# A change to a kernel

A Trainium2 kernel in Tile. Each change is traced through the code before it is run; then its result is given, and at the end why.

## The inputs

From the reference program:

~~~python
D_MODEL = 1024
BATCH = 1
SEQ = 512
DEPTH = 2
CONV_WIDTH = 31
RET_HEADS = 4
RET_QK_DIM = D_MODEL
RET_V_DIM = 2 * D_MODEL
RET_HEAD_QK = RET_QK_DIM // RET_HEADS
RET_HEAD_V = RET_V_DIM // RET_HEADS
RET_CHUNK = 128
ROPE_BASE = 10000.0
FFN_DIM = 2816
FFN_CONV_WIDTH = 3
N_MIXERS = 2
N_CONV_LAYERS = (DEPTH + 1) // 2
N_RET_LAYERS = DEPTH // 2
EPS = 1e-6
kernel_name = "hybrid_conformer_conv_retnet_convffn"
_drawn_inputs = setup_inputs
def setup_inputs(seed: int = 0) -> dict:
    key = jax.random.key(seed)
    ks = jax.random.split(key, 20)
    D, F = D_MODEL, FFN_DIM
    na, nb = N_CONV_LAYERS, N_RET_LAYERS
    def nrm(k, shape, scale):
        return jax.random.normal(k, shape, dtype=jnp.float32) * scale
    ret_in = 2 * RET_QK_DIM + 2 * RET_V_DIM
    return {
        "x": nrm(ks[0], (BATCH, SEQ, D), 1.0),
        "positions": jnp.broadcast_to(jnp.arange(SEQ, dtype=jnp.int32)[None, :], (BATCH, SEQ)),
        "conv_w_in": nrm(ks[1], (na, D, 2 * D), D ** -0.5),
        "conv_dw_w": nrm(ks[2], (na, CONV_WIDTH, D), CONV_WIDTH ** -0.5),
        "conv_dw_b": nrm(ks[3], (na, D), 0.01),
        "conv_ln_g": 1.0 + nrm(ks[4], (na, D), 0.01),
        "conv_ln_b": nrm(ks[5], (na, D), 0.01),
        "conv_w_out": nrm(ks[6], (na, D, D), D ** -0.5),
        "ret_w_in": nrm(ks[7], (nb, D, ret_in), D ** -0.5),
        "ret_gn_g": 1.0 + nrm(ks[8], (nb, RET_V_DIM), 0.01),
        "ret_w_out": nrm(ks[9], (nb, RET_V_DIM, D), RET_V_DIM ** -0.5),
        "ffn_w_in": nrm(ks[10], (DEPTH, D, 2 * F), D ** -0.5),
        "ffn_dw_w": nrm(ks[11], (DEPTH, FFN_CONV_WIDTH, F), FFN_CONV_WIDTH ** -0.5),
        "ffn_dw_b": nrm(ks[12], (DEPTH, F), 0.01),
        "ffn_w_out": nrm(ks[13], (DEPTH, F, D), F ** -0.5),
        "norm_mix_g": 1.0 + nrm(ks[14], (DEPTH, D), 0.01),
        "norm_ffn_g": 1.0 + nrm(ks[15], (DEPTH, D), 0.01),
        "final_g": 1.0 + nrm(ks[16], (D,), 0.01),
    }
def setup_inputs(seed=0):
    import zlib
    import numpy as np
    out = dict(_drawn_inputs(seed))
    spreads = {}
    factors = {'conv_dw_b': 3.586,
     'conv_ln_g': 6.156,
     'conv_ln_b': 6.655,
     'ret_gn_g': 8.0,
     'ffn_dw_b': 7.971,
     'norm_mix_g': 4.522,
     'norm_ffn_g': 5.243,
     'final_g': 5.711}
    for name, (base, spread) in spreads.items():
        noise = np.random.default_rng([zlib.crc32(name.encode()), seed]).standard_normal(out[name].shape)
        drawn = base * np.exp(spread * noise) if base else spread * noise
        out[name] = __import__('jax').numpy.asarray(drawn.astype(out[name].dtype))
    for name, factor in factors.items():
        out[name] = (out[name] * factor).astype(out[name].dtype)
    return out
~~~

## The kernel

This version passes the check below. Parts that the changes do not touch are left out, as marked.

~~~python
from contextlib import ExitStack, nullcontext
import numpy as np
import concourse.bass as bass
import concourse.tile as tile
from concourse import mybir
from concourse._compat import with_exitstack
F32 = mybir.dt.float32
F32R = mybir.dt.float32r
I32 = mybir.dt.int32
AF = mybir.ActivationFunctionType
ALU = mybir.AluOpType
PSUM = bass.MemoryType.PSUM
P = 128
D = 1024
S = 512
KD = D // P
NTB = S // P
CW = 31
H = 4
DK = 256
DV = 512
F = 2816
NF = F // P
EPS = 1e-6
GROUPS = [[(0, 8, False), (8, 14, True), (14, 22, True)], [(0, 6, False), (6, 12, True), (12, 18, True), (18, 22, True)]]
N_WARM = 12
ON_PE = (3, 4, 6, 7)
PHASED = (6, 7)
N_PL = 10
SEQ = ("m0 m1 m2 b3 b4 t0 m3 t1 m4 t2 m5 p3 b6 m6 t5 p4 b7 s m7 c0 c1 c2 p6 c3 c4 c5 c6 h p7 qa e7a w5 ua qb e7b")
SEQ_OUT = {0: "va", 6: "ub vb"}
ON_DVE = 3
SHIFT = (0, 1)
PH = 4
WIDE = 64
ACC = (0, 1, 2, 3, 4, 5, 6)
HALF = {"": (0, S), "a": (0, S // 2), "b": (S // 2, S)}
PAD = CW - 1
NSH = 9
GC = P // PH
NM = NSH * PH * GC
COLS = {"mg": 16, "fg": 16, "dwb": 8, "lng": 8, "lnb": 8, "taps": CW * KD, "dwp": PH * len(PHASED), "fw0": 4 * NF, "fw1": 4 * NF}
N_COLS = sum(COLS.values())
N_CONV = 12
def _out_chunks(f0, f1, small_first):
    n = f1 - f0
    first = n % 4 if small_first and n % 4 else min(4, n)
    sizes = [first] + [4] * ((n - first) // 4) + ([(n - first) % 4] if (n - first) % 4 else [])
    return [(sum(sizes[:i]), m) for i, m in enumerate(sizes)]
def _chunks():
    out, blocks, pairs = [], [], []
    def cols(w, l, r0, nk, *ranges, apart=False):
        out.append((w, l, r0, nk, ranges, apart))
    for c in range(2):
        cols("conv_w_in", 0, 0, 8, (c * P, P), (D + c * P, P))
    for c in range(1, 4):
        cols("conv_w_in", 0, 0, 8, (D + 256 * c, 256))
        cols("conv_w_in", 0, 0, 8, (256 * c, 256))
    for g in range(2):
        for kc in range(2):
            cols("conv_w_out", 0, 512 * kc, 4, (512 * g, 512))
    def ffn(l):
        for f0, f1, by_blocks in GROUPS[l]:
            for f in range(f0, f1, 2):
                if by_blocks:
                    pairs.append(len(out))
                    for kc in range(2):
                        cols("ffn_w_in", l, 512 * kc, 4, (f * P, 256), (F + f * P, 256), apart=True)
                else:
                    cols("ffn_w_in", l, 0, 8, (f * P, 256))
                    cols("ffn_w_in", l, 0, 8, (F + f * P, 256))
            for g in range(2):
                for k0, kn in _out_chunks(f0, f1, l == 1 and f1 == NF and g == 1):
                    cols("ffn_w_out", l, (f0 + k0) * P, kn, (512 * g, 512))
    def qk(h):
        for part in range(2):
            cols("ret_w_in", 0, 0, 8, (D * part + DK * h, DK))
    def vg(h, part):
        for kc in range(2):
            cols("ret_w_in", 0, 512 * kc, 4, (2 * D + 2 * D * part + DV * h, DV))
    def vg_blocks(h):
        blocks.append(len(out))
        for kc, part in ((0, 0), (0, 1), (1, 1), (1, 0)):
            cols("ret_w_in", 0, 512 * kc, 4, (2 * D + 2 * D * part + DV * h, DV))
    def ro(h, groups=(0, 1)):
        for g in groups:
            cols("ret_w_out", 0, DV * h, 4, (512 * g, 512))
    ffn(0)
    qk(0)
    vg(0, 0)
    vg(0, 1)
    for h in range(1, H):
# ... lines 93 to 99 left out
LINE = 256
MAGIC = 12582912.0
TWO_PI = float(np.float32(6.283185))
def inv_two_pi_parts():
    v = 0x28BE60DB9391054A7F09D5F47D4D377036D8A5664F10E4107F9458EAF7AEF158
    parts, shift = [], 256
    for i in range(4):
        w = (v >> (shift - 18 - 16 * i)) & (0x3FFFF if i == 0 else 0xFFFF)
        parts.append(float(w) * 2.0 ** (-18 - 16 * i))
    return parts
@with_exitstack
def trunk(ctx, tc, xt_d, positions, ret_gn_g, final_g, weights_d, cols_d, mats_d, ident_d, decay_d, invf_d, out):
    nc = tc.nc
    pe, act, dve, pool = nc.tensor, nc.scalar, nc.vector, nc.gpsimd
    cp = ctx.enter_context(tc.tile_pool(name="cp", bufs=1))
    wp = ctx.enter_context(tc.tile_pool(name="wp", bufs=1))
    xp = ctx.enter_context(tc.tile_pool(name="xp", bufs=1))
    sp = ctx.enter_context(tc.tile_pool(name="sp", bufs=4))
    pp = ctx.enter_context(tc.tile_pool(name="pp", bufs=8, space=PSUM))
    xp8 = ctx.enter_context(tc.tile_pool(name="xp8", bufs=8))
    conv_scope = ExitStack()
    sp.tile([P, 3 * LINE // 16], F32, tag="pad", bufs=1, name="pad")
    cv = conv_scope.enter_context(tc.tile_pool(name="cv", reuse_waits="tile", bufs=2))
    def psum(name):
        return pp.tile([P, S], F32, tag="ps", name=name)
    def keep_warm(n):
        ps = psum(f"warm{len(warm)}")
        warm.append(ps)
        for _ in range(n):
            pe.matmul(ps[:, :P], ones, ones, start=True, stop=True)
    warm = []
    def pe_in_order():
        return tc.issue_after(next(i for i in reversed(nc.cur_bb.bb.instructions) if i.engine == mybir.EngineType.PE))
# ... lines 133 to 144 left out
    def load_weights(i, ends=None):
        nk, ncol = descs[i]
        raw = wp.tile([P, 2048], F32, tag="wr", bufs=4, name=f"wr{i}")
        raws[i] = raw
        ends = ends or [nk * ncol]
        for o, e in zip([0] + ends, ends):
            with tc.issue_after(behind[i]) if i in behind else nullcontext():
                latest[2] = nc.sync.dma_start(raw[:, o:e], weights_d[i, :, o:e])
            yield
    def split_weights(i, ends=None, unit=None):
        if i not in raws:
            next(load_weights(i))
        yield from split_raw(raws.pop(i), i, i if unit is None else unit, ends)
    def split_raw(raw, i, unit, ends=None):
# ... lines 159 to 161 left out
        def at(k, c0, c1):
            o = (k % per) * ncol
            return his[k // per][:, o + c0:o + c1], los[k // per][:, o + c0:o + c1]
        for s in range(0, nk * ncol, 1024):
            hi = wp.tile([P, 1024], F32R, tag="wh", bufs=4, name=f"wh{unit}_{s}")
            lo = wp.tile([P, 1024], F32R, tag="wl", bufs=4, name=f"wl{unit}_{s}")
# ... lines 168 to 180 left out
    FACTORS = ((0, None), (0, 1), (0, 2), (3, None), (1, 2), (0, 3), (2, None))
    def emit_weights(unit):
        i, n = units[unit]
        if i in pairs:
            for _ in split_raw(pair_factor(i, n), i, unit):
                pass
            return
        if n is None:
            for _ in split_weights(i, unit=unit):
                pass
            return
        if n == 0:
            for j in range(4):
                next(load_weights(i + j))
        to, add = FACTORS[n]
# ... lines 196 to 203 left out
        for _ in split_raw(raw, i, unit):
            pass
    sum_pool = [None]
    def prepare_pair(i):
        for j in (i, i + 1):
            next(load_weights(j))
        w = raws[i, "sum"] = sum_pool[0].tile([P, 1024], F32, tag="ws", bufs=1, name=f"ws{i}")
        dve.tensor_tensor(out=w, in0=raws[i][:, :1024], in1=raws[i][:, 1024:], op=ALU.add)
        pool.dma_start(raws[i][:, 1024:], weights_d[i + 1, :, 1024:], accum_op=ALU.add)
    def pair_factor(i, n):
        for j in (i, i + 2) if n == 3 else (i,):
            if j in pairs and j not in raws:
                prepare_pair(j)
        w11, w12, w = raws[i][:, :1024], raws[i][:, 1024:], raws[i, "sum"]
        w21, w22 = raws[i + 1][:, :1024], raws[i + 1][:, 1024:]
        if n == 1:
            pool.dma_start(w11, w12, accum_op=ALU.add)
        if n == 2:
            pool.dma_start(w21, w11, accum_op=ALU.add)
        return (w11, w21, w, w11, w12, w21, w22)[n]
    def weights_ahead(n):
        while state["emitted"] < min(state["used"] + n, len(units)):
            emit_weights(state["emitted"])
            state["emitted"] += 1
    def weights(ahead=1):
        i = state["used"]
        weights_ahead(1 + ahead)
        state["used"] += 1
        return ready.pop(i)
    def mm3(ps, wh, wl, xh, xl, first, last, **check):
        pe.matmul(ps, wh, xh, start=first, stop=False, **check)
        pe.matmul(ps, wl, xh, start=False, stop=False, **check)
        pe.matmul(ps, wh, xl, start=False, stop=last, **check)
    def mm3_all(pss, ws, xh, xl, first, last):
        for ps, (wh, wl) in zip(pss, ws):
            pe.matmul(ps, wh, xh, start=first, stop=False)
        for ps, (wh, wl) in zip(pss, ws):
            pe.matmul(ps, wl, xh, start=False, stop=False)
        for ps, (wh, wl) in zip(pss, ws):
            pe.matmul(ps, wh, xl, start=False, stop=last)
    ones = cp.tile([P, P], F32, name="ones")
    pool.memset(ones, 1.0)
    keep_warm(N_WARM)
    minus_half = cp.tile([P, NTB], F32, name="minus_half")
    pool.memset(minus_half, -0.5)
    ident = cp.tile([P, P], F32, name="ident")
    prm = cp.tile([P, N_COLS], F32, name="prm")
# ... lines 251 to 257 left out
    N_FIRST = COLS["mg"]
    by_phase = cp.tile([P, PH, WIDE // PH], F32, name="by_phase")
# ... lines 260 to 262 left out
    xs_all = cp.tile([P, KD, S], F32, name="xT")
    xT = [xs_all[:, k, :] for k in range(KD)]
    def rsqrt_small(v, n, name):
        p = v.shape[0]
        y = sp.tile([P, 8], F32, tag="rq_y", name=name + "y")[:p, :n]
        pool.tensor_tensor(out=y, in0=v, in1=minus_half[:p, :n], op=ALU.pow)
        return y
    class Rstd:
        def __init__(self, name):
            self.name = name
        def stats(self, acc):
            name = self.name
            ps = psum(name + "s")
            for tb in range(NTB):
                pe.transpose(ps[:, tb * P:(tb + 1) * P], acc[:, tb * P:(tb + 1) * P], ident)
            v = sp.tile([P, NTB], F32, tag="rs_v", name=name + "v")
            dve.tensor_reduce(out=v, in_=ps.rearrange("p (t f) -> p t f", f=P), axis=mybir.AxisListType.X, op=ALU.add)
            dve.tensor_scalar(out=v, in0=v, scalar1=1.0 / D, scalar2=EPS, op0=ALU.mult, op1=ALU.add)
            self.r = rsqrt_small(v, NTB, name)
        def bcast(self, eng=dve):
            name = self.name
            dg = xp.tile([P, NTB, P], F32, tag="nsq", bufs=2, name=name + "d")
            self.diag = eng.tensor_tensor(out=dg, in0=ident[:, None, :].to_broadcast([P, NTB, P]),
                                          in1=self.r[:, :, None].to_broadcast([P, NTB, P]), op=ALU.mult).ins
            pb = psum(name + "b")
            pe.matmul(pb, ones, dg.rearrange("p t f -> p (t f)"), start=True, stop=True)
            self.rb = xp.tile([P, S], F32, tag="rbc", bufs=2, name=name + "r")
            act.copy(self.rb, pb)
    def split(src, name, tags, hp, gain=None):
        hi = hp.tile([P, S], F32R, tag=tags[0], name=name + "h")
        lo = hp.tile([P, S], F32R, tag=tags[1], name=name + "l")
        if gain is None:
            to_hi, to_lo = (t.rearrange("p (a n) -> p a n", n=src.shape[2]) if len(src.shape) > 2 else t for t in (hi, lo))
            latest[0] = act.copy(to_hi, src)
            latest[1] = dve.tensor_tensor(out=to_lo, in0=src, in1=to_hi.bitcast(F32), op=ALU.subtract)
        else:
            latest[0] = act.activation(hi, src, AF.Copy, scale=gain)
            latest[1] = dve.scalar_tensor_tensor(out=lo, in0=src, scalar=gain, in1=hi.bitcast(F32), op0=ALU.mult, op1=ALU.subtract)
        return hi, lo
    class Norm(Rstd):
        def __init__(self, gain, name):
            super().__init__(name)
            self.gain, self.xs = gain, []
            self.acc = xp.tile([P, S], F32, tag="nacc", bufs=1, name=name + "acc")
        def split(self, k):
            self.xs.append(split(xT[k], f"{self.name}x{k}", ("xh", "xl"), xp8, self.gain[:, k:k + 1]))
        def square(self, k):
            square_into(self.acc, xT[k], k, self.name)
        def add(self, k):
            self.split(k)
            self.square(k)
        def stats(self):
            super().stats(self.acc)
    def square_into(acc, src, k, name):
        if k == 0:
            act.activation(acc, src, AF.Square)
        else:
            sq = xp.tile([P, S], F32, tag="nsq", bufs=2, name=f"{name}sq{k}")
            act.activation(sq, src, AF.Square)
            (pool if k < KD - 1 else dve).tensor_tensor(out=acc, in0=acc, in1=sq, op=ALU.add)
    QB = 32
    def blocks(t):
        return t.rearrange("p (a b q) -> p a b q", a=NTB, q=QB)
    def by_quarter(t):
        return t.rearrange("p (b a q) -> p a b q", a=NTB, q=QB)
    def quarters(dst, src, *engs):
        for p in range(P // QB):
            for c in range(P // QB):
                engs[c % len(engs)].dma_start(dst[c * QB:(c + 1) * QB, :, p, :], src[p * QB:(p + 1) * QB, c, :, :])
# ... lines 332 to 364 left out
    cos = cp.tile([P, S], F32, name="cos")
    sin = cp.tile([P, S], F32, name="sin")
    def rotary_tables(rp):
        homes = [("rbc", 2, xp), ("nacc", 1, xp), ("nsq", 2, xp), ("nsq", 2, xp), ("r0", 1, rp), ("r1", 1, rp)]
        prod, near, turn, *c = (p_.tile([P, S], F32, tag=tag, bufs=n, name=f"rot{j}") for j, (tag, n, p_) in enumerate(homes))
        posi, ang = prod.bitcast(I32), near
        invf = cp.tile([P, 1], F32, name="invf")
        with tc.issue_after(latest[0].ins):
            act.dma_start(posi, positions.partition_broadcast(P))
            act.dma_start(invf, invf_d)
        pool.tensor_copy(ang, posi)
        pool.tensor_scalar(out=ang, in0=ang, scalar1=invf, scalar2=None, op0=ALU.mult)
        q = inv_two_pi_parts()
        def turns(dst, src):
            dve.tensor_scalar(out=near, in0=src, scalar1=MAGIC, scalar2=-MAGIC, op0=ALU.add, op1=ALU.add)
            return dve.tensor_tensor(out=dst, in0=src, in1=near, op=ALU.subtract)
        yield
        with tc.issue_after(latest[1].ins):
            for j in range(2):
                dve.tensor_scalar(out=c[j].bitcast(I32), in0=ang.bitcast(I32), scalar1=-65536, scalar2=None,
                                  op0=ALU.bitwise_and)
                dve.tensor_tensor(out=c[2] if j else ang, in0=ang, in1=c[j], op=ALU.subtract)
        yield
        terms = [(j, i) for j, parts in ((0, 4), (1, 3), (2, 3)) for i in reversed(range(parts))]
        for m, (j, i) in enumerate(terms):
            with tc.issue_after(latest[1].ins):
                dve.tensor_scalar(out=prod, in0=c[j], scalar1=q[i], scalar2=None, op0=ALU.mult)
                if (i, j) == (0, 0):
                    turns(prod, prod)
                turns(prod if m else turn, prod)
                if m:
                    dve.tensor_tensor(out=turn, in0=turn, in1=prod, op=ALU.add)
            yield
        with tc.issue_after(latest[1].ins):
            turns(turn, turn)
            dve.tensor_scalar(out=prod, in0=turn, scalar1=0.25, scalar2=None, op0=ALU.add)
            turns(prod, prod)
        act.activation(sin, turn, AF.Sin, scale=TWO_PI)
        act.activation(cos, prod, AF.Sin, scale=TWO_PI)
    ss0 = sp.tile([P, 1], F32, tag="ss0", bufs=1, name="ss0")
    with conv_scope:
# ... lines 406 to 423 left out
        for k in range(KD):
# ... lines 425 to 431 left out
            for j in range(k - 3, k - 1 if k < KD - 1 else KD):
                sq = late if j == 0 else xp.tile([P, S], F32, tag="rbc" if j > 5 else "nsq", bufs=2, name=f"n0sq{j}")
# ... lines 434 to 440 left out
        for k in range(KD):
            for i in range(2):
                with pe_in_order():
                    mm3_all(first[2 * i:2 * i + 2], [ws[i](k, j * P, (j + 1) * P) for j in range(2)], *x0[k], k == 0,
                            k == KD - 1)
                hook = {(6, 0): n0.stats, (7, 0): n0.bcast}.get((k, i))
                if hook:
                    with pe_in_order():
# ... lines 449 to 451 left out
        def tap(t, k):
            r = t * KD + k
            return at_col["taps"][:, r:r + 1]
        cs, hps, pls = {}, {}, {}
        sh4 = cv.tile([P, P], F32, tag="sh4", bufs=1, name="sh4")
        shift = cv.tile([P, S], F32, tag="shift", bufs=1, name="shift")
        def conv_mm(i, half, which, w, o):
            t0, t1 = HALF[half]
            ps = psum(f"c{which}{i}{half}")[:, :t1 - t0]
            for k in range(KD):
                xh, xl = x0[k]
                mm3(ps, *w(k, o, o + P), xh[:, t0:t1], xl[:, t0:t1], k == 0, k == KD - 1)
            return ps
        mats, phs, gate, gates, taps_end = {}, {}, [None, None], [0], [None]
        def conv_mats(i, _):
            m = cv.tile([P, PH, NM], F32, tag="cmat", bufs=2, name=f"cmat{i}")
            with tc.issue_after(latest[2].ins):
                nc.sync.dma_start(m, mats_d[ON_PE.index(i)])
            mats[i] = [m[:, g].rearrange("p (s q) -> p s q", s=NSH) for g in range(PH)]
        def conv_gated(out, i, half, pg, pa):
            rb = n0.rb
            g = cv.tile([P, S], F32, tag="cgr", bufs=3, name=f"cgr{i}{half}")
            dve.tensor_tensor(out=g, in0=pg, in1=rb, op=ALU.mult)
            act.activation(g, g, AF.Sigmoid)
            g_ins = pool.tensor_tensor(out=g, in0=g, in1=rb, op=ALU.mult).ins
            if i == KD - 1:
                gate.append(g_ins)
            gates[0] += half != "b"
            if len(out.shape) > 2:
                pa, g = (t.rearrange("c (a p) -> c a p", p=PH) for t in (pa, g))
            gate[1] = dve.tensor_tensor(out=out, in0=pa, in1=g, op=ALU.mult).ins
        def conv_phases_in(i, half, pg, pa):
            a0, a1 = (t // PH for t in HALF[half])
            hq = cv.tile([P, PH, P], F32, tag="hq", bufs=2, name=f"hq{i}{half}")
            if i not in phs:
                phs[i] = cv.tile([P, PH, NSH - 1 + P], F32, tag="ph", bufs=2, name=f"ph{i}")
                pool.memset(phs[i][:, :, :NSH - 1], 0.0)
            ph = phs[i]
            conv_gated(hq[:, :, a0:a1].rearrange("c p a -> c a p"), i, half, pg, pa)
            for p in range(PH):
                nc.sync.dma_start(ph[p * GC:(p + 1) * GC, :, NSH - 1 + a0:NSH - 1 + a1], hq[:, p, a0:a1])
        def conv_phases(i, _):
# ... lines 494 to 499 left out
            if i in PHASED:
                yd = cv.tile([P, PH, P], F32, tag="hq", bufs=2, name=f"yd{i}")
                cs[i] = cv.tile([P, PH, P], F32, tag="cs", bufs=8, name=f"cs{i}")
# ... lines 503 to 509 left out
            else:
                cs[i] = cv.tile([P, S], F32, tag="cs", bufs=8, name=f"cs{i}")
                src = cv.tile([P, PH, P], F32, tag="hq", bufs=2, name=f"yb{i}")
                dst = cv.tile([P, PH, P], F32, tag="cgr", bufs=3, name=f"cq{i}")
# ... lines 514 to 520 left out
        def conv_glu(i, half, pg, pa):
            hp = cv.tile([P, PAD + S], F32, tag="hp", bufs=3, name=f"hp{i}")
            pool.memset(hp[:, :PAD], 0.0)
            conv_gated(hp[:, PAD:], i, half, pg, pa)
            hps[i] = hp
        def conv_pool_taps(i):
            hp = hps[i]
            pl = cv.tile([P, S], F32, tag="pla", bufs=2, name=f"pla{i}")
            pls[i] = pl
            for t in range(N_PL):
                if t == 0:
                    act.activation(pl, hp[:, t:t + S], AF.Identity, scale=tap(t, i), bias=dwb[:, i:i + 1])
                else:
                    tm = cv.tile([P, S], F32, tag="plt", bufs=2, name=f"plt{i}_{t}")
                    act.activation(tm, hp[:, t:t + S], AF.Copy, scale=tap(t, i))
                    gate[0] = pool.tensor_tensor(out=pl, in0=pl, in1=tm, op=ALU.add).ins
        def conv_dve_taps(i):
            hp = hps[i]
            a = psum(f"tp{i}")
            for t in range(N_PL, CW):
                if t == N_PL:
                    dve.tensor_scalar(out=a, in0=hp[:, t:t + S], scalar1=tap(t, i), scalar2=None, op0=ALU.mult)
                else:
                    dve.scalar_tensor_tensor(out=a, in0=hp[:, t:t + S], scalar=tap(t, i), in1=a, op0=ALU.mult, op1=ALU.add)
            c = cv.tile([P, S], F32, tag="cs", bufs=8, name=f"cs{i}")
            taps_end[0] = dve.tensor_tensor(out=c, in0=a, in1=pls[i], op=ALU.add).ins
            cs[i] = c
        def step_s(*_):
            ps = psum("cshift")
            for n, i in enumerate(SHIFT):
                pe.matmul(ps, ones, cs[i], start=n == 0, stop=n == len(SHIFT) - 1)
            act.activation(shift, ps, AF.Copy, scale=1.0 / (len(SHIFT) * P))
            for q in range(PH):
                c = slice(q * GC, (q + 1) * GC)
                act.activation(sh4[c], ps[c].rearrange("p (a q) -> p q a", q=PH)[:, q], AF.Copy,
                               scale=1.0 / (len(SHIFT) * P))
        def step_w(n, _):
            ps = psum(f"warm{len(warm)}")
            warm.append(ps)
            h = x0[KD - 1][0]
            for _ in range(n):
                pe.matmul(ps, h[:, :P], h, start=True, stop=True)
        sums, part, yds, added, cuts = {}, {}, {}, [None], []
        def of_half(half):
            return slice(*(t // PH for t in HALF[half]))
        def step_c(i, _):
# ... lines 567 to 578 left out
            sq = xp.tile([P, S], F32, tag="nsq", bufs=2, name=f"lnsq{i}")
            act.activation(sq, c, AF.Square)
            ahead = yds[PHASED[0]][1] if PHASED[0] in yds else None
            for which, t in (("d", c), ("q", sq)):
                ps = dst = part[which]
                if i in PHASED:
                    dst = part[which] = cv.tile([P, PAD + S], F32, tag="hp", bufs=3, name="lnf" + which)[:, :S].rearrange(
# ... lines 586 to 594 left out
        def step_h(*_):
            emit_weights(state["emitted"])
            second[0] = split_weights(state["emitted"] + 1)
            split_behind[state["emitted"] + 1, 0] = added[0],
            next(second[0])
            added[0] = latest[1].ins
            state["emitted"] += 2
        second = [None]
        def step_q(_, half):
            sums[half] = psum("ln" + half)[:P // 2].rearrange("p (w q r) -> p w q r", w=2, r=WIDE)
            for w, which in enumerate("dq"):
                for q in range(PH):
                    pe.matmul(sums[half][:, w, q], part[which][:, q, of_half(half)], ones[:, :WIDE],
                              start=(w, q) == (0, 0), stop=False)
        def step_e(i, half):
            yd, _ = yds[i]
            if half == "a":
                sq = cv.tile([P, PAD + S], F32, tag="hp", bufs=3, name=f"lnsq{i}")[:, :S].rearrange(
# ... lines 613 to 617 left out
            for g in range(PH):
                for w, t in enumerate((yd, sq)):
                    pe.matmul(sums[half][:, w, :, :WIDE // PH], t[:, g, of_half(half)], by_phase, start=False,
                              stop=(g, w) == (PH - 1, 1))
        wts, waiting = {}, []
# ... lines 623 to 635 left out
        def step_t(i, _):
            conv_pool_taps(i)
            conv_dve_taps(i)
        zs = [[xp8.tile([P, S], F32R, tag=tag, name=f"z{i}{tag[1]}") for tag in ("xh", "xl")] for i in range(KD)]
        spreads, late, lns = {}, [None], {}
        def step_u(_, half):
            n = P // 2
            st = sp.tile([P, 2, PH], F32, tag="lnst", bufs=2, name="lnst" + half)[:n]
            m, v = st[:, 0, :], st[:, 1, :]
            msq = sp.tile([P, PH], F32, tag="lnm", bufs=2, name="lnmsq" + half)[:n]
# ... lines 646 to 652 left out
            for j, t in enumerate((m, r)):
                dg = xp.tile([P, S], F32, tag="nsq", bufs=2, name=f"lnd{half}{j}")[:n, :S // 2]
# ... lines 655 to 659 left out
                with pe_in_order():
                    pe.matmul(pbs[j], ones[:n], dg, start=True, stop=True)
                if half == "a" and j == 0:
                    with pe_in_order():
# ... lines 664 to 667 left out
        def step_v(_, half):
# ... lines 669 to 671 left out
            mb = xp.tile([P, S], F32, tag="rbc", bufs=2, name="lnmb" + half)[:, :2 * P]
            latest[0] = act.copy(mb, pm)
            for i in range(KD):
                c = src = cs[i] if i in PHASED else cs[i][:, tok]
                dst, sh = c, mb
                if i in PHASED:
                    if half == "a":
                        lns[i] = cv.tile([P, S], F32, tag="plt", bufs=2, name=f"ln{i}")
# ... lines 680 to 701 left out
        def run(words):
            for word in words.split():
                digits = "".join(c for c in word if c.isdigit())
                with pe_in_order(), ExitStack() as order:
                    for ins in (gate[0], gate[-1], taps_end[0]) if word[0] == "c" and gates[0] == KD else ():
                        order.enter_context(tc.issue_after(ins))
                    steps[word[0]](int(digits or 0), word[1 + len(digits):])
        run(SEQ)
        n1 = Norm(ffn_g[0], "n1")
        proj_out(zs, "co", n1, between=lambda k: run(SEQ_OUT.get(k, "")))
    N2, SKEW = S // 2, 8
    class Factors:
        def __init__(self, norm, xs, pool_, other, in_place=False, skew=SKEW):
            self.norm, self.xs, self.other, self.made = norm, xs, other, {} if in_place else None
            self.sums = []
            for half, ahead, behind_ in ("h", skew, 0), ("l", 0, LINE // 4 - skew if skew else 0):
                t = pool_.tile([P, ahead + 16 * N2 + behind_], F32R, tag=f"s{half}", bufs=1, name=f"{norm.name}s{half}")
                self.sums.append(t[:, ahead:ahead + 16 * N2].rearrange("p (a b n) -> p a b n", a=4, b=4))
        def normed(self, k):
            n = self.norm
            if self.made and k in self.made:
                return self.made[k]
            if self.made is None:
                t = xp.tile([P, S], F32, tag="nsq", bufs=2, name=f"{n.name}n{k}")
            else:
                t = self.made[k] = xT[k]
            dve.scalar_tensor_tensor(out=t, in0=xT[k], scalar=n.gain[:, k:k + 1], in1=n.rb, op0=ALU.mult, op1=ALU.mult)
            return t
        def sums_of(self, k):
            x1, x2 = self.normed(k), self.normed(k + 4)
            lo, hi = slice(0, N2), slice(N2, S)
            a = xp.tile([P, 2, N2], F32, tag="nacc", bufs=1, name=f"{self.norm.name}sa{k}")
# ... lines 734 to 742 left out
        def normed_split(self, k):
            self.xs[k] = split(self.normed(k), f"{self.norm.name}n{k}", ("xh", "xl"), xp8)
        def factor(self, which):
            if which[0] == "s":
                j = int(which[1]) - 1
                return [tuple(u[:, k, j, :] for u in self.sums) for k in range(4)]
            t = slice(0, N2) if which[1] == "1" else slice(N2, S)
            return [tuple(u[:, t] for u in self.xs[k + (4 if which[2] == "2" else 0)]) for k in range(4)]
    def ffn_blocks(fp, l, norm, f0, f1, left, side=None):
        ys = []
        for f in range(f0, f1, 2):
            def bank(which):
                return [psum(f"f{which}{l}_{f + j}")[:, :N2] for j in range(2)]
            def product(pss, which, first=False):
                w = weights()
                for j, ps in enumerate(pss):
                    for k, (xh, xl) in enumerate(left.factor(which)):
                        mm3(ps, *w(k, j * P, (j + 1) * P), xh, xl, first and k == 0, k == 3, skip_group_check=not first)
            def kept(pss, name):
                if l == 0:
                    tiles = [fp.tile([P, N2], F32, tag=name, bufs=2, name=f"{name}{l}_{f + j}") for j in range(2)]
                else:
                    home, n = ("nacc", 1) if name == "q1" else ("nsq", 2)
                    t = xp.tile([P, 2, N2], F32, tag=home, bufs=n, name=f"{name}{l}_{f}")
                    tiles = [t[:, 0], t[:, 1]]
                for t, ps in zip(tiles, pss):
                    act.copy(t, ps)
                return tiles
            lo, hi = slice(0, N2), slice(N2, S)
            aps = [fp.tile([P, S + 32], F32, tag="ap", bufs=2, name=f"ap{l}_{f + j}") for j in range(2)]
            us = [fp.tile([P, S], F32, tag="fy", bufs=2, name=f"fy{l}_{f + j}") for j in range(2)]
            z = bank("z")
            product(z, "x11", True)
            q1 = kept(z, "q1")
            x = bank("x")
            product(x, "x12", True)
            for j in range(2):
                dve.memset(aps[j][:, :2], 0.0)
                dve.tensor_tensor(out=aps[j][:, 2:2 + N2], in0=x[j], in1=q1[j], op=ALU.add)
            p = bank("p")
            product(p, "s1", True)
            product(z, "s2")
            u1 = kept(z, "u1")
            product(z, "s3")
            u2 = kept(z, "u2")
            for j in range(2):
                dve.tensor_tensor(out=us[j][:, hi], in0=p[j], in1=u2[j], op=ALU.subtract)
            product(z, "x22")
            ts = []
            for j in range(2):
                act.copy(aps[j][:, 2 + N2:2 + S], z[j])
                ts.append(taps(fp, l, f + j, aps[j]))
            product(p, "s4")
            for j in range(2):
                dve.tensor_tensor(out=us[j][:, lo], in0=p[j], in1=u1[j], op=ALU.subtract)
                dve.tensor_tensor(out=us[j], in0=us[j], in1=ts[j], op=ALU.mult)
                ys.append(split(us[j], f"y{l}_{f + j}", ("yh", "yl"), fp))
                next(side or iter(()), None)
        return ys
    def taps(fp, l, f, ap):
        def wc(j):
            return fw[l][:, j * NF + f:j * NF + f + 1]
        t = fp.tile([P, S], F32, tag="ft", bufs=3, name=f"ft{l}_{f}")
        act.activation(t, ap[:, 2:2 + S], AF.Identity, scale=wc(2), bias=wc(3))
        dve.scalar_tensor_tensor(out=t, in0=ap[:, 1:1 + S], scalar=wc(1), in1=t, op0=ALU.mult, op1=ALU.add)
        dve.scalar_tensor_tensor(out=t, in0=ap[:, 0:S], scalar=wc(0), in1=t, op0=ALU.mult, op1=ALU.add)
        act.activation(t, t, AF.Silu)
        return t
    def ffn_half(fp, l, norm, f0, f1, hooks=(), side=None, each=None):
        ys, wt, mid = [], {}, {}
        hooks = list(hooks)
        def mm(f):
            if f % 2 == 0:
                wt["a"] = weights()
                wt["u"] = weights()
            o = (f % 2) * P
            mid[f] = []
            for which in "au":
                ps = psum(f"f{which}{l}_{f}")
                for k in range(KD):
                    mm3(ps, *wt[which](k, o, o + P), *norm.xs[k], k == 0, k == KD - 1)
                mid[f].append(ps)
                hook = hooks.pop(0) if hooks else None
                if hook:
                    hook()
        def evac(f):
            pa, pu = mid.pop(f)
            ap = fp.tile([P, S + 32], F32, tag="ap", bufs=2, name=f"ap{l}_{f}")[:, :2 + S]
            pool.memset(ap[:, :2], 0.0)
            dve.tensor_tensor(out=ap[:, 2:], in0=pa, in1=norm.rb, op=ALU.mult)
            t = taps(fp, l, f, ap)
            scaled = pool.tensor_tensor(out=t, in0=t, in1=norm.rb, op=ALU.mult)
            y = fp.tile([P, S], F32, tag="fy", bufs=2, name=f"fy{l}_{f}")
            product = dve.tensor_tensor(out=y, in0=pu, in1=t, op=ALU.mult)
            ys.append(split(y, f"y{l}_{f}", ("yh", "yl"), fp))
            if side is not None and f >= 2:
                with tc.issue_after(scaled.ins), tc.issue_after(product.ins):
                    next(side, None)
        mm(f0)
        for f in range(f0 + 1, f1):
            mm(f)
            evac(f - 1)
            if each is not None:
                next(each, None)
        evac(f1 - 1)
        return ys
    with ExitStack() as es:
        fp = es.enter_context(tc.tile_pool(name="f0", reuse_waits="tile", bufs=8))
        sum_pool[0] = fp
        left = Factors(n1, list(n1.xs), fp, lambda name: fp.tile([P, 2, N2], F32, tag="fy", bufs=2, name=name))
        def sums_of_x():
            yield
            for k in range(4):
                left.sums_of(k)
                yield
        for n, (f0, f1, by_blocks) in enumerate(GROUPS[0]):
            if by_blocks:
                ys = ffn_blocks(fp, 0, n1, f0, f1, left, rot)
            else:
                ys = ffn_half(fp, 0, n1, f0, f1, (None, n1.stats, n1.bcast), each=sums_of_x())
                for k in range(KD):
                    left.normed_split(k)
                rot = rotary_tables(fp)
                next(rot)
            n2 = Norm(mix_g[1], "n2") if f1 == NF else None
            proj_out(ys, f"fo{n}", n2)
        assert next(rot, None) is None
    with ExitStack() as es:
        rt = es.enter_context(tc.tile_pool(name="rt", reuse_waits="tile", bufs=2))
        rt6 = es.enter_context(tc.tile_pool(name="rt6", reuse_waits="tile", bufs=4))
        rt4 = es.enter_context(tc.tile_pool(name="rt4", reuse_waits="tile", bufs=4))
        xs = list(n2.xs)
        rot = [cos, sin]
        def fold():
            for j, t in enumerate((cos, sin)):
                rot[j] = xp.tile([P, S], F32, tag="nsq", bufs=2, name=f"rot{j}")
                pool.tensor_tensor(out=rot[j], in0=t, in1=n2.rb, op=ALU.mult)
        hooks = [n2.stats, n2.bcast, fold]
        left = Factors(n2, xs, rt, lambda name: rt.tile([P, 2, N2], F32, tag="u2", bufs=1, name=name), skew=0)
        def ret_qk(h, yt=None):
            qk, pss = [], []
            for part in range(2):
                w = weights()
                behind_w = latest[0].ins, latest[1].ins
                ps = [psum(f"qk{h}{part}{c}") for c in range(2)]
                pss.append(ps)
                for c in range(2):
                    for k in range(KD):
                        mm3(ps[c], *w(k, c * P, (c + 1) * P), *xs[k], k == 0, k == KD - 1)
                    if hooks:
                        hooks.pop(0)()
            with tc.issue_after(behind_w[0]), tc.issue_after(behind_w[1]):
                ys = ret_y(h - 1, yt) if h else None
            behind_y = latest[1].ins
            if h:
                i, _ = units[state["emitted"]]
                cast_behind[i] = latest[0].ins
                if h < H - 1:
                    split_behind[i, 0] = split_behind[i, 1024] = behind_y,
            rs = rt.tile([P, 5, S], F32, tag="rs", bufs=1, name=f"rs{h}")
            c_, s_ = (cos, sin) if h else rot
            for part in range(2):
                ps = pss[part]
                for c in range(2):
                    a, b = rs[:, 2 * c, :], rs[:, 2 * c + 1, :]
                    with tc.issue_after(behind_y) if h else nullcontext():
                        dve.tensor_tensor(out=a, in0=ps[c], in1=c_, op=ALU.mult)
                        dve.tensor_tensor(out=b, in0=ps[1 - c], in1=s_, op=ALU.mult)
                    pool.tensor_tensor(out=a, in0=a, in1=b, op=ALU.add if c else ALU.subtract)
                    qk.append(split(a, f"qk{h}{part}{c}", ("qvh", "qvl"), rt6))
            if h:
                i = next(j for j in squares if j >= i)
                sums_behind[i] = latest[1].ins
                if h == H - 1:
                    split_behind[i, 0] = split_behind[i, 1024] = latest[1].ins,
            return qk, ys
        def load_gn(h):
            gn = rt.tile([P, DV], F32, tag="gn", bufs=1, name=f"gn{h}")
            act.dma_start(gn, ret_gn_g[:, DV * h:DV * (h + 1)].partition_broadcast(P))
            return gn
        def gated(g, src, gn, **scale):
            act.activation(g, src, AF.Silu, **scale)
            pool.tensor_tensor(out=g, in0=g, in1=gn, op=ALU.mult)
        def ret_vg(h, part):
            res = []
            if part:
                gn = load_gn(h)
                gg = rt.tile([P, NTB, DV], F32, tag="gg", bufs=1, name=f"gg{h}")
# ... lines 931 to 947 left out
        def ret_vg_blocks(h):
            gn = load_gn(h)
            gg = rt.tile([P, NTB, DV], F32, tag="gg", bufs=1, name=f"gg{h}")
            v = [None] * NTB
            def product(ps, which, first=False):
                w = weights()
                for tb in range(2):
                    for k, (xh, xl) in enumerate(left.factor(which)):
                        t = slice(tb * P, (tb + 1) * P)
                        mm3(ps[tb], xh[:, t], xl[:, t], *w(k, 0, 512), first and k == 0, k == 3, skip_group_check=not first)
            def kept(ps, name, tiles):
                for t, p in zip(tiles, ps):
                    act.copy(t, p)
                return tiles
            z, p, x = ([psum(f"vg{h}{which}{tb}") for tb in range(2)] for which in "zpx")
            product(z, "x11", True)
            q1 = kept(z, "q1", [xp.tile([P, S], F32, tag="nsq", bufs=2, name=f"q{h}{tb}") for tb in range(2)])
            product(p, "s1", True)
            product(z, "s2")
            u1 = kept(z, "u1", [xp.tile([P, S], F32, tag="rbc", bufs=2, name=f"u{h}{tb}") for tb in range(2)])
            product(x, "x12", True)
            for tb in range(2):
                t = rt.tile([P, DV], F32, tag="sct", bufs=2, name=f"vs{h}{tb}")
# ... lines 971 to 973 left out
            u2 = kept(z, "u2", [xp.tile([P, S], F32, tag="nacc", bufs=1, name=f"uu{h}0"),
                                rt.tile([P, S], F32, tag="u2", bufs=1, name=f"uu{h}1")])
# ... lines 976 to 987 left out
        def ret_scores(h, qk, pss):
            (q0, q1, k0, k1) = qk
            dm = rt.tile([P, S], F32, tag="dm", bufs=1, name=f"dm{h}")
            act.dma_start(dm, decay_d[h])
            both = rt.tile([P, 5, S], F32R, tag="rs", bufs=1, name=f"sch{h}").rearrange("p a s -> p (a s)")
            sc, o = [], 0
            for j in range(NTB):
# ... lines 995 to 1000 left out
                t = rt.tile([P, S], F32, tag="sct", bufs=2, name=f"sct{h}{j}")
# ... lines 1002 to 1008 left out
        def ret_o(h, sc, v, gg):
            mv = sp.tile([P, NTB, 2], F32, tag="mv", bufs=2, name=f"mv{h}")
            pso = []
            for i in range(NTB):
# ... lines 1013 to 1016 left out
                st = sp.tile([P, 6], F32, tag="bst", bufs=2, name=f"bst{h}{i}")
# ... lines 1018 to 1020 left out
            var = sp.tile([P, NTB], F32, tag="gvar", bufs=2, name=f"gvar{h}")
            dve.tensor_scalar(out=var, in0=mv[:, :, 1], scalar1=EPS, scalar2=None, op0=ALU.add)
            r = rsqrt_small(var, NTB, f"gr{h}")
            nb = sp.tile([P, NTB], F32, tag="gnb", bufs=2, name=f"gnb{h}")
            dve.scalar_tensor_tensor(out=nb, in0=mv[:, :, 0], scalar=-1.0, in1=r, op0=ALU.mult, op1=ALU.mult)
            for i in range(NTB):
                t = rt.tile([P, DV], F32, tag="sct", bufs=2, name=f"on{h}{i}")
                act.activation(t, pso[i], AF.Identity, scale=r[:, i:i + 1], bias=nb[:, i:i + 1])
                pool.tensor_tensor(out=gg[i], in0=gg[i], in1=t, op=ALU.mult)
        def ret_t(h, gg):
            if h == H - 1:
                return gg
            sq = rt.tile([P, 5, S], F32, tag="rs", bufs=1, name=f"yq{h}")[:, :4].rearrange(
                "p c (e i q) -> p c e i q", i=NTB, q=QB)
            for i in range(NTB):
                dve.transpose(sq[:, :, :, i, :].rearrange("p c e q -> p e c q"),
                              gg[i].rearrange("p (e c q) -> p e c q", e=4, q=QB))
            yt = rt.tile([P, 4, 4, P], F32, tag="gg", bufs=1, name=f"yt{h}")
            yt = yt.rearrange("p b e n -> p e b n")
            quarters(yt, sq.rearrange("p c e i q -> p c e (i q)"), nc.sync, nc.scalar)
            return yt
        def ret_y(h, yt):
            if h == H - 1:
                ys = []
                for e in range(4):
                    ps = psum(f"yt{h}{e}")
                    for i in range(NTB):
                        pe.transpose(ps[:, i * P:(i + 1) * P], yt[i][:, e * P:(e + 1) * P], ident)
                    ys.append(split(ps, f"yt{h}{e}", ("yth", "ytl"), rt4))
                return ys
            return [split(yt[:, e], f"yt{h}{e}", ("yth", "ytl"), rt4) for e in range(4)]
        qk, _ = ret_qk(0)
# ... lines 1053 to 1065 left out
        for h in range(1, H):
            qk, ys = ret_qk(h, yt)
            proj_out(ys, f"ro{h - 1}", None, order=by_quarter, groups=(0,) if h == H - 1 else (0, 1))
            sc = ret_scores(h, qk, None)
            v, gg = ret_vg_blocks(h)
            ret_o(h, sc, v, gg)
            yt = ret_t(h, gg)
        proj_out(ys, f"ro{H - 2}", None, order=by_quarter, groups=(1,))
        ys = ret_y(H - 1, yt)
        n3 = Norm(ffn_g[1], "n3")
        proj_out(ys, f"ro{H - 1}", n3)
    with ExitStack() as es:
        fp = es.enter_context(tc.tile_pool(name="f1", reuse_waits="tile", bufs=6))
        lp = es.enter_context(tc.tile_pool(name="lp", reuse_waits="tile", bufs=1))
        xt = lp.tile([P, NTB, 4, KD * QB], F32, name="xt")
        sum_pool[0] = fp
        fgb = (cos, sin)
        for g in range(2):
            act.dma_start(fgb[g], final_g[512 * g:512 * (g + 1)].partition_broadcast(P))
        lefts = []
        def between():
            xq = fp.tile([P, SKEW + 16 * N2], F32, tag="sh", bufs=1, name="xq")[:, SKEW:].rearrange(
# ... lines 1088 to 1092 left out
            left = Factors(n3, list(n3.xs), fp, lambda name: fp.tile([P, 2, N2], F32, tag="fy", bufs=2, name=name), True)
# ... lines 1094 to 1100 left out
        ssq = sp.tile([P, NTB, 2], F32, tag="ssq", bufs=1, name="ssq")
        def finish(n, g, tb, ps):
            d = xt[:, tb].rearrange("p a (k q) -> p k a q", q=QB)[:, 4 * g:4 * g + 4]
            if n < len(GROUPS[1]) - 1:
                dve.tensor_tensor(out=d, in0=blocks(ps), in1=d, op=ALU.add)
                return
            dv, d = d, xT[2 * tb + g]
            dve.tensor_tensor(out=blocks(d), in0=blocks(ps), in1=dv, op=ALU.add)
            j = xp.tile([P, S], F32, tag="nsq", bufs=2, name=f"junk{tb}{g}")
# ... lines 1110 to 1115 left out
            vv = sp.tile([P, 1], F32, tag="fv", name=f"fv{tb}")
# ... lines 1117 to 1121 left out
            nc.sync.dma_start(out[0, tb * P:(tb + 1) * P, 512:], d)
        for n, (f0, f1, by_blocks) in enumerate(GROUPS[1]):
            if by_blocks:
                ys = ffn_blocks(fp, 1, n3, f0, f1, lefts[0])
            else:
                side = between()
                ys = ffn_half(fp, 1, n3, f0, f1, (None, n3.stats, n3.bcast), each=side)
                for _ in side:
                    pass
            nk = len(ys)
            for g in range(2):
                last = n == len(GROUPS[1]) - 1 and g == 1
                ps = [psum(f"lo{n}{g}{tb}") for tb in range(NTB)]
                groups = []
                for k0, kn in _out_chunks(f0, f1, last):
                    groups += [(k0 + k, k, w) for w in [weights()] for k in range(kn)]
                    if last and k0 + kn < nk and k0 > 0:
                        continue
                    for tb in range(NTB):
                        for f, k, w in groups:
                            yh, yl = ys[f]
                            mm3(ps[tb], yh[:, tb * P:(tb + 1) * P], yl[:, tb * P:(tb + 1) * P], *w(k, 0, 512),
                                f == 0, f == nk - 1)
# ... lines 1145 to 1148 left out
def _constants():
    ident = np.eye(P, dtype=np.float32)
    gamma = 1.0 - np.exp2(-5.0 - np.arange(H, dtype=np.float64))
    dist = np.arange(S)[None, :] - np.arange(P)[:, None]
    decay = np.where(dist[None] >= 0, gamma[:, None, None] ** np.maximum(dist, 0)[None], 0.0) * DK ** -0.5
    e = np.arange(0, DK, 2, dtype=np.float32) / np.float32(DK)
    invf = np.float32(1.0) / np.power(np.float64(10000.0), e.astype(np.float64)).astype(np.float32)
    return {"ident": ident, "decay": decay.astype(np.float32), "invf": invf.astype(np.float32).reshape(P, 1)}
def _matrices(w):
    t = PH * np.arange(NSH)[None, :, None] + np.arange(PH)[None, None, :] - np.arange(PH)[:, None, None]
    padded = np.concatenate([w, np.zeros((1, D), w.dtype)])
    v = padded[np.where((t >= 0) & (t < CW), CW - 1 - t, CW)]
    v = v.reshape(PH, NSH, PH, KD, GC, PH)[:, :, :, list(ON_PE)]
    m = np.zeros((len(ON_PE), PH, GC, PH, NSH, PH, GC), w.dtype)
    for c in range(GC):
        m[:, :, c, :, :, :, c] = v[..., c, :].transpose(3, 0, 4, 1, 2)
    return m.reshape(len(ON_PE), P, PH, NM)
def _packed(inputs):
    chunks = _chunks()[0]
    out = np.zeros((len(chunks), P, 2048), np.float32)
    for i, (name, l, r0, nk, ranges, apart) in enumerate(chunks):
        w = np.asarray(inputs[name])[l, r0:r0 + nk * P].reshape(nk, P, -1)
        rows = [w[:, :, c0:c0 + n] for c0, n in ranges]
        rows = np.concatenate([t.transpose(1, 0, 2).reshape(P, -1) for t in (rows if apart else [np.concatenate(rows, axis=2)])],
                              axis=1)
        out[i, :, :rows.shape[1]] = rows
    return out
def _columns(inputs):
    def col(*names):
        return np.concatenate([np.asarray(inputs[n])[i].reshape(-1, P) for n, i in names]).T
    dwp = np.asarray(inputs["conv_dw_b"])[0].reshape(KD, GC, PH)
    parts = {"mg": col(("norm_mix_g", 0), ("norm_mix_g", 1)), "fg": col(("norm_ffn_g", 0), ("norm_ffn_g", 1)),
             "dwb": col(("conv_dw_b", 0)), "lng": col(("conv_ln_g", 0)), "lnb": col(("conv_ln_b", 0)),
             "taps": col(("conv_dw_w", 0)),
             "dwp": np.concatenate([np.tile(dwp[i], (PH, 1)) for i in PHASED], axis=1)}
    for l in range(2):
        parts[f"fw{l}"] = col(("ffn_dw_w", l), ("ffn_dw_b", l))
    assert [parts[n].shape[1] for n in COLS] == list(COLS.values())
    return np.concatenate([parts[n] for n in COLS], axis=1)
def kernel(**inputs):
    import concourse.bacc as _bacc
    from concourse.bass_utils import run_bass_kernel_spmd as _run
    nc = _bacc.Bacc("TRN2", target_bir_lowering=False, num_devices=1, dynamic_dma_scratch_size=1024)
    arrays, args = {}, []
    def give(name, a):
        a = np.ascontiguousarray(a)
        arrays[f"in_{name}_dram"] = a
        args.append(nc.dram_tensor(f"in_{name}_dram", a.shape, mybir.dt.from_np(a.dtype), kind="ExternalInput").ap())
# ... lines 1197 to 1204 left out
    args.append(nc.dram_tensor("out_0_dram", (1, S, D), F32, kind="ExternalOutput").ap())
    with tile.TileContext(nc, schedule_with_timeline_sim=True) as tc:
        trunk(tc, *args)
    r = _run(nc, [arrays], core_ids=[0])
    return r.results[0]["out_0_dram"]
~~~

## The check

Each version is built for the chip and then run in the instruction-level simulator with its race detector on. The run must end, and the outputs must be finite and agree with the reference within bounds. A version can fail by a data race, a semaphore race, a deadlock, NaN or inf, wrong values, a read of memory that it has not written, or a refusal by the build. The simulator fills memory that was never written with NaN and refuses most reads of bytes that still belong to an earlier tile. Tile gives a tile its slot at its first write; tiles of one tag take their slots in the order in which the code first writes them, while other ready work may be reordered; a deadlock over slots is found when the kernel is built.

## Change 1, to the kernel above

~~~diff
--- before.py
+++ after.py
@@ -22,7 +22,7 @@
 F = 2816
 NF = F // P
 EPS = 1e-6
-GROUPS = [[(0, 8, False), (8, 14, True), (14, 22, True)], [(0, 6, False), (6, 12, True), (12, 18, True), (18, 22, True)]]
+GROUPS = [[(0, 4, False), (4, 10, True), (10, 14, True), (14, 22, True)], [(0, 6, False), (6, 12, True), (12, 18, True), (18, 22, True)]]
 N_WARM = 12
 ON_PE = (3, 4, 6, 7)
 PHASED = (6, 7)
@@ -859,7 +859,10 @@
             if by_blocks:
                 ys = ffn_blocks(fp, 0, n1, f0, f1, left, rot)
             else:
-                ys = ffn_half(fp, 0, n1, f0, f1, (None, n1.stats, n1.bcast), each=sums_of_x())
+                side = sums_of_x()
+                ys = ffn_half(fp, 0, n1, f0, f1, (None, n1.stats, n1.bcast), each=side)
+                for _ in side:
+                    pass
                 for k in range(KD):
                     left.normed_split(k)
                 rot = rotary_tables(fp)
~~~

### Trace

1. Hunk 1 regroups layer 0 of the FFN from 8+6+8 to 4+6+4+8 blocks of f. It touches the chunk list, `pairs`, the weight units (tags `wr`, `wh`, `wl`, `ws`), the number of `yh`/`yl` tiles per group, and the trips of `rot`. Hunk 2 names the generator `side` and drains it after `ffn_half`. It touches tags `sh`, `sl`, `nsq`, `nacc` and `fy`.

2. Coverage. Ranges (0,4), (4,10), (10,14), (14,22) cover 0 to 21 once each. The host packs through the same `_chunks()` and the kernel iterates the same `GROUPS[0]`. Are pair widths legal? Each range has an even length, so `range(f0, f1, 2)` pairs exactly, with 2, 3, 2 and 4 pairs.

3. Chunk counts for layer 0. Group (0,4): 2×2 input chunks. `_out_chunks(0,4,False)` has n=4, first=4, sizes [4], so one output chunk per g: 6 in all. Group (4,10): 3×2, sizes [4,2], two per g: 10. Group (10,14): 2×2 plus 2 = 6. Group (14,22): 4×2, sizes [4,4], 12. The conv part stays at 2+6+4 = 12 chunks ahead of `ffn(0)`, so `N_CONV` is unaffected. `blocks` and `pairs` store `len(out)`, so they move with the list. The lines forming `units`, `squares` and `behind` are left out.

4. Weight consumption. `ffn_half` takes `a` and `u` at f=0 and f=2, four weights against four chunks. `ffn_blocks` takes x11, x12, s1, s2, s3, x22, s4, seven per pair, as `pair_factor` offers seven factors. `proj_out` is left out; printed calls already give it four ys (`ro`), six and eight, so a length of four is a served case.

5. The sums generator. It yields once, then after each `sums_of(k)`, k=0..3: five yields. `ffn_half(0,4)` runs `each` for f=1,2,3, which is three trips: the bare yield, k=0, k=1. Without more, k=2 and k=3 would be missing from `sums`, and `factor("s1")` reads all four k. `for _ in side: pass` runs k=2 and k=3 and ends the generator. The reads are closed by the drain.

6. Do the drained sums read valid operands? `normed` reads `n.rb`, made by the third hook, which pops at k=2 of the first `mm(f0)` bank. `xT[k]` is next changed by `proj_out`, later in code, and the dependency is tracked. `n1.xs` is then replaced only in `left.xs`, a copy; the new `xh`/`xl` tiles take slots of the old eight and wait for the last matmuls of `ffn_half`, all emitted earlier.

7. Can the drain deadlock over slots? `sums_of` takes two `nsq` tiles, one `nacc`, and one `fy` through `other`; its inner lines are partly left out. In the half trips it already ran after an `evac`; the drain follows `evac(3)` in the same relation, with y3's readers in its own `split`, already traced. No tile of these tags stays live past its call. It holds nothing the PE needs for earlier work.

8. Rotary trips. `rotary_tables` yields 1+1+10 = 12 times. One `next` is spent before the blocks, 11 more reach the last yield, the 12th runs `sin` and `cos` and ends. Blocks offer 6+4+8 = 18 calls; previously 14. After (4,10) six are spent, after (10,14) ten, and the twelfth falls in the first pair of (14,22). Later calls meet an exhausted generator with default None, and the final assert holds.

9. Do live rotary tiles collide? They hold one `rbc`, `nacc` and one of the two `nsq` slots until trip 12. In layer 0 `kept` uses `fp` tags, not `nsq`. The first claimants are `Norm` n2 in the last `proj_out`, constructed only when `f1 == NF`, after all eight calls of that group. The extra `proj_out` `fo2` has norm None, as `fo1` had with the same tiles live. So the holding span ends before the claim.

10. Pair staging. At the fourth factor, `n == 3`, `pair_factor` prepares i+2 when it is a pair. `ws` has one slot; its reader n=2 is emitted before the next `prepare_pair` writes it. At the last pair of (10,14), i+2 is an output chunk, not in `pairs`. Two output chunks follow, then a pair: two `wr` slots for them and two for the pair fit four. `sum_pool[0]` is set to `fp` before `ffn_half`, so the first pair's preparation near the end of `fo0` finds it.

11. `yh`/`yl` have eight slots in `fp`; the largest group still has eight, and smaller groups need fewer. No tag or shape grows, so no space sum is needed. Four more f blocks go through the factored product, with the same three-term split; the rounding added is of the kind 14 blocks already carried.

12. Weighing: the riskiest new access is the read of `sums` for k=2,3 in group (4,10), closed by `for _ in side`. The remaining doubt sits in left-out index tables and in `proj_out`. The forecast is a pass.

Verdict before the run: it passes the check (chance of passing: 88 in 100).

### Result

The version passed the check.

## Why change 1 passed

A near version read memory that it had not written, or went out of bounds:

~~~text
RuntimeError: Attempt to read data for sbuf tensor n1sh_1810 (id: 251) accessed memory that's potentially conflicting with
  - hp1_353 (line 522, id: 73)
  - cq3_860 (line 513, id: 152)
  - lnfd_1181 (line 585, id: 183)
~~~

From that version to this one:

~~~diff
--- before.py
+++ after.py
@@ -860,5 +860,8 @@
                 ys = ffn_blocks(fp, 0, n1, f0, f1, left, rot)
             else:
-                ys = ffn_half(fp, 0, n1, f0, f1, (None, n1.stats, n1.bcast), each=sums_of_x())
+                side = sums_of_x()
+                ys = ffn_half(fp, 0, n1, f0, f1, (None, n1.stats, n1.bcast), each=side)
+                for _ in side:
+                    pass
                 for k in range(KD):
                     left.normed_split(k)
~~~

The break is in `sums`, whose high part `n1sh` the message names. `Factors` creates both tiles whole, so a missing `sums_of(k)` raises no Python error. `sums_of_x` stops at a bare `yield` and then after each k from 0 to 3, so all four calls need five advances. `ffn_half` advances `each` once per f in `range(f0 + 1, f1)`. With (0, 8) that was seven trips, which protected the passing kernel. With (0, 4) it is three: the bare yield, k=0 and k=1. `factor("s1")` then reads all four k in group (4, 10).

`for _ in side: pass` runs k=2 and k=3 before the first `ffn_blocks`. Without it, the near version's message names a read of `n1sh_1810` whose bytes conflict with `hp1_353`, `cq3_860` and `lnfd_1181`. Those three are tiles of the closed `cv` pool, and nothing had rewritten those bytes. The message does not name k; k=2 and k=3 follow from the code.

The deciding rule is the check's refusal of bytes that still belong to an earlier tile, shown by the message. The trip count comes from the code. The rotary generator is safe too: it needs 12 calls from the blocks and gets 18. Behaviour on a chip is not run.

The trace in hindsight. The forecast was right. Step 5 decided it: three trips, five yields, and the drain supplying k=2 and k=3. The recount agrees on 6, 10, 6 and 12 chunks, on 12 rotary calls against 18 offered, and on 14 factored blocks becoming 18. Step 6 misplaces the third hook: `hooks.pop(0)` stands after the loop over k, so one hook is popped per bank, and `n1.bcast` runs after the `a` bank of `mm(f0 + 1)`, not at k=2 of the first bank. That is still before the first `evac` and the first trip of `side`, so its conclusion about `n.rb` holds. Step 7 rested partly on left-out lines of `sums_of`, including its use of `fy`; steps 3, 4 and 10 leaned on the unseen unit tables, `proj_out` and `emit_weights`. The pass settles, for the build and simulator, that the drain causes no slot deadlock, that the regrouped weight order is consistent, and that the added rounding stays within bounds.

To carry over. When a group that drives a side generator is shortened, count the generator's yields against the loop's new trips, and confirm that a drain finishes it before the first reader of the tiles it fills.
